# A change to a kernel

A Trainium2 kernel in raw Bass. Each change is traced through the code before it is run; then its result is given, and at the end why.

## The inputs

From the reference program:

~~~python
D_MODEL = 1024
BATCH = 1
SEQ = 1024
DEPTH = 1
DEC_BATCH = 8
DEC_SEQ = 16
PAST_LEN = 256
CHUNK = 64
HEAD_DIM = 64
D_MIX = D_MODEL
D_FOX = D_MIX // 4
H_FOX = D_FOX // HEAD_DIM
D_BAND = D_MIX // 4
H_BAND = D_BAND // HEAD_DIM
D_LRU = D_MIX // 2
LRU_BLOCKS = 8
LRU_BW = D_LRU // LRU_BLOCKS
LRU_CONV = 4
RGLRU_C = 8.0
BAND_PREV = 8
BAND_LEN = (BAND_PREV + 1) * CHUNK
BAND_KEEP = BAND_PREV * CHUNK
REL_CLIP = 128
N_REL = REL_CLIP + CHUNK
D_FF = 3 * D_MODEL
FFN_CONV = 3
FOX_QBLOCK = 128
RMS_EPS = 1e-6
NEG_INF = -1e30
ATTN_SCALE = HEAD_DIM ** -0.5
SPLIT_SIZES = (D_FOX, D_FOX, D_FOX, H_FOX, D_LRU, D_LRU, D_BAND, D_BAND, D_BAND)
N_IN = 3 * D_FOX + H_FOX + 2 * D_LRU + 3 * D_BAND
kernel_name = 'hybrid_streaming_encoder_step'
~~~

The reference program's inputs, by name, type and shape:

~~~text
x_prompt: float32 [1, 1024, 1024]
x_sample: float32 [8, 16, 1024]
cache_fox_k: float32 [1, 8, 256, 4, 64]
cache_fox_v: float32 [1, 8, 256, 4, 64]
cache_fox_logf: float32 [1, 8, 256, 4]
cache_band_k: float32 [1, 8, 256, 4, 64]
cache_band_v: float32 [1, 8, 256, 4, 64]
state_lru_h: float32 [1, 8, 512]
state_lru_conv: float32 [1, 8, 3, 512]
state_ffn_conv: float32 [1, 8, 2, 3072]
norm_g: float32 [1, 4, 1024]
w_in: float32 [1, 1024, 2564]
b_forget: float32 [1, 4]
lru_conv_w: float32 [1, 4, 512]
lru_conv_b: float32 [1, 512]
lru_wa: float32 [1, 8, 64, 64]
lru_ba: float32 [1, 512]
lru_wx: float32 [1, 8, 64, 64]
lru_bx: float32 [1, 512]
lru_lambda: float32 [1, 512]
rel_bias: float32 [1, 4, 192]
w_out: float32 [1, 1024, 1024]
w_up: float32 [1, 1024, 6144]
ffn_conv_w: float32 [1, 3, 3072]
ffn_conv_b: float32 [1, 3072]
w_down: float32 [1, 3072, 1024]
~~~

## The kernel

This version passes the check below. Parts that the changes do not touch are left out, as marked.

~~~python
import itertools
from contextlib import ExitStack
import concourse.bass as bass
from concourse import mybir
F32 = mybir.dt.float32
F32R = mybir.dt.float32r
BF16 = mybir.dt.bfloat16
ALU = mybir.AluOpType
ACT = mybir.ActivationFunctionType
AX = mybir.AxisListType
P = 128
D = 1024
KD = D // P
SEQ = 1024
NPT = SEQ // P
NS, TS = 8, 16
T = SEQ + NS * TS
NT = T // P
CW = T // 3
# ... lines 20 to 27 left out
FT = DFF // P
PW = CW
KH = KD // 2
NSTEPS_D = 3 * FT
NREL = 192
BANDW = 640
# ... lines 34 to 37 left out
SK = PAST + TS
# ... lines 39 to 41 left out
FH = FCONV - 1
FPAD = FH + SEQ + NS * (FH + TS)
FW = FPAD - FH
# ... lines 45 to 68 left out
    for j, after in enumerate(GATES_AFTER):
# ... lines 70 to 97 left out
STEPS = attention_steps()
# ... lines 99 to 111 left out
W_OUT_ORDER = (8, 4, 1, 2, 5, 0, 3, 6, 7)
# ... lines 113 to 151 left out
B_CHAIN, B_P2, B_P3, B_P5, B_CG, B_P4, B_CV = 0, 1, 2, 3, 4, 6, 7
GATE, S2, S1, S4, S3, VAL = range(1, 7)
# ... lines 154 to 160 left out
        self.eng, self.sem, self.base, self.n = eng, sem, 0, 0
# ... lines 162 to 165 left out
def encoder_step(nc, i, o):
    with ExitStack() as ctx:
        def sb(name, shape, dt=F32, stack=ctx):
            return stack.enter_context(nc.sbuf_tensor(name, shape, dt))
        def sem(name):
            return ctx.enter_context(nc.semaphore(name))
# ... lines 172 to 177 left out
        stat = sb("stat", [P, 320])
        logf = sb("logf", [P, NT, H])
        with ExitStack() as s:
            act_hi = sb("act_hi", [P, KD, T], F32R, s)
            act_lo = sb("act_lo", [P, KD, T], F32R, s)
# ... lines 183 to 199 left out
        with ExitStack() as s:
# ... lines 201 to 203 left out
        with ExitStack() as s:
            w_hi = sb("w_hi", [P, 3, 2048], F32R, s)
            w_lo = sb("w_lo", [P, 3, 2048], F32R, s)
        with ExitStack() as s:
            cache_k_low = sb("cache_k_low", [P, NS // 2, 2, DH], F32, s)
            cum_b = sb("cum_b", [P, H, SEQ], F32, s)
# ... lines 210 to 222 stand in the diff
        def raw_half(r):
            return raw_all[:, 1040 * (r % 2):1040 * (r % 2 + 1)] if r // 2 == FV else raw[:, r % 2, :]
        with ExitStack() as s:
            x_in = sb("x_in", [P, 3, D], F32, s)
            y_in = sb("y_in", [P, 2, D], F32, s)
# ... lines 228 to 239 stand in the diff
            xpad = sb("xpad", [P, LPAD], F32, s)
            xconv = sb("xconv", [P, LW], F32, s)
            gate_r = sb("gate_r", [P, LW], F32, s)
            gate_i = sb("gate_i", [P, LW], F32, s)
            stage = sb("stage", [P, 2, 3, DH], F32, s)
        with ExitStack() as s:
# ... lines 246 to 252 left out
        with ExitStack() as s:
            sb("probs_gap", [P, 2 * 2048], F32, s)
            early_hi = sb("early_hi", [P, KD, P], F32R, s)
            early_lo = sb("early_lo", [P, KD, P], F32R, s)
        with ExitStack() as s:
            wx_hi = sb("wx_hi", [P, 2048], F32R, s)
            wx_lo = sb("wx_lo", [P, 2048], F32R, s)
            y2 = sb("y2", [P, D], F32, s)
            x1 = sb("x1", [P, D], F32, s)
            x_res = sb("x_res", [P, D], F32, s)
# ... lines 263 to 268 stand in the diff
        cache_cum = probs_t[0:H * NS, 1, 0:PAST]
        new_cum = probs_t[0:H, 1, PAST:PAST + P]
        rel_rows = k_rows[:, 0:6, :].rearrange("p a b -> p (a b)").rearrange("p (h c) -> p h c", h=H)
        state_rows = probs_t[:, 1, 512:1024]
        PS = ctx.enter_context(nc.psum_tensor("PS", [P, 8, 512], F32))
# ... lines 274 to 277 left out
        f_dram = nc.dram_tensor("f_scratch", [DFF, T], F32, kind="Internal").ap()
# ... lines 279 to 304 left out
        EPSC = 32
        RMIN, RSUM, RINV = 34, 38, 42
        SS1, SS2, SS3 = 48, 57, 66
# ... lines 308 to 320 left out
        dve_step = sem("dve_step")
# ... lines 322 to 326 left out
        lo_ready = sem("lo_ready")
# ... lines 328 to 380 left out
        mixed = sem("mixed")
        mix_sq = sem("mix_sq")
        x1_ready = sem("x1_ready")
        x1_sq = sem("x1_sq")
        y2_ready = sem("y2_ready")
        y2_turned = sem("y2_turned")
        x1_stored = sem("x1_stored")
        h2_hi = sem("h2_hi")
        h2_lo = sem("h2_lo")
        t2_ready = sem("t2_ready")
        t4_ready = sem("t4_ready")
        t_hi_ready = sem("t_hi_ready")
        t_lo_ready = sem("t_lo_ready")
# ... lines 394 to 399 stand in the diff
        cg_done = sem("cg_done")
        p6_done = sem("p6_done")
        p5_done = sem("p5_done")
        p3_done = sem("p3_done")
        p4_done = sem("p4_done")
        p7_done = sem("p7_done")
        cv_done = sem("cv_done")
        p1_done = sem("p1_done")
        p1_copied = sem("p1_copied")
# ... lines 409 to 419 left out
        dw_loaded = [sem("dw_loaded0"), sem("dw_loaded1")]
        f_loaded = [sem("f_loaded0"), sem("f_loaded1")]
        dw_hi_ready = sem("dw_hi_ready")
        f_hi_ready = sem("f_hi_ready")
        down_lo_ready = sem("down_lo_ready")
        step_done = sem("step_done")
# ... lines 426 to 439 left out
        MIX_AHEAD = 3
# ... lines 441 to 448 left out
        def mixed_banks(t):
            if t == 0:
                return 0
            return 6 if t % 2 == 0 else 2
# ... lines 453 to 476 left out
        def keys_of(n):
            st = STEPS[n]
            if st[0] == "kt":
                return kt_s[:, 2 * st[1]:2 * st[1] + 2, :, :].rearrange("p b t c -> p (b t c)"), 1024
# ... lines 481 to 504 stand in the diff
            assert NO % 2 == 1 and STEPS[n] == ("kf", n)
            if n < 2:
                return PS[:, (6, 4)[n]:(8, 6)[n], :].rearrange("p b c -> p (b c)")
# ... lines 508 to 513 left out
        def _(sp):
# ... lines 515 to 519 left out
            sp.dma_start(gains[:, 0, :], i["norm_g"][0, 0:1, :].to_broadcast([P, D])).then_inc(gain_loaded, 16)
# ... lines 521 to 524 left out
            def load_in(r):
                c0 = UNITS[r // 2][1]
                k0 = 4 * (r % 2)
# ... lines 528 to 550 left out
            for q in range(8):
                r = R_OUT + q
                h, k0 = q // 4, 2 * (q % 4)
# ... lines 554 to 566 left out
            def load_up_val(j, c0):
                sp.dma_start(raw[:, 1, :].rearrange("p (k c) -> p k c", k=KD),
                             w_up[:, c0].rearrange("(k p) c -> p k c", p=P)).then_inc(up_val_loaded, 16)
# ... lines 570 to 573 left out
            for t in range(NT):
                if t == 0:
                    sp.wait_ge(att_out_used, outputs_until(LAST["sb"]))
                else:
                    sp.wait_ge(x1_ready, t)
                sp.dma_start(x_res[:, :], rows_of(xp, xs, W_OUT_ORDER[t])).then_inc(res_loaded, 16)
            sp.wait_ge(y2_ready, NT)
            sp.dma_start(gains[:, 0, :], i["norm_g"][0, 3:4, :].to_broadcast([P, D])).then_inc(gain3_loaded, 16)
            def load_next_up(j):
                sp.wait_ge(up_lo_ready, j * 6 + GATE)
                sp.wait_ge(sums_ready, j * 4 + 4)
                load_up_gate(j + 1, bass.ds(j * P + P, P))
                sp.wait_ge(up_lo_ready, j * 6 + VAL)
                load_up_val(j + 1, bass.ds(j * P + (DFF + P), P))
            def store_f(j):
                sp.wait_ge(f_ready, j + 1)
                sp.dma_start(f_dram[bass.ds(j * P, P), :], f_out[:, :]).then_inc(f_stored, 16)
# ... lines 591 to 595 left out
            def load_down(n):
                tiles, k = divmod(n, FT)
                if n == 0:
                    sp.wait_ge(up_lo_ready, (FT - 1) * 6 + GATE)
                    sp.wait_ge(sums_ready, 4 * FT)
                elif n == 1:
                    sp.wait_ge(up_lo_ready, (FT - 1) * 6 + VAL)
# ... lines 603 to 610 stand in the diff
                  .then_inc(f_loaded[n % 2], 16)
            def store_y(t):
# ... lines 613 to 615 left out
            for n in range(NSTEPS_D):
# ... lines 617 to 619 left out
                if n == X1_BACK_AT[0]:
                    sp.wait_ge(x1_stored, 16 * NT)
# ... lines 622 to 632 left out
        def _(pool):
# ... lines 634 to 654 left out
            for slot, row, src in loads:
                pool.dma_start(chan_rows[row:row + src.shape[0], slot, :], src).then_inc(chan_loaded, 16)
# ... lines 657 to 744 left out
            def fourth_operand(t, n):
                pool.wait_ge(t2_ready, n + 1)
                left = mix[:, KH:KD, t * P:(t + 1) * P]
                pool.tensor_tensor(left, mix[:, KH:KD, PW + t * P:PW + (t + 1) * P], left, ALU.subtract)\
                    .then_inc(t4_ready, 1)
            made = 0
            def store_x1(t):
                pool.wait_ge(x1_ready, t + 1)
                pool.dma_start(rows_of(yp, ys, W_OUT_ORDER[t]), x1[:, :]).then_inc(x1_stored, 16)
            for t in range(NT - 1):
                store_x1(t)
                if t >= 1 and is_second(t - 1):
# ... lines 757 to 763 stand in the diff
                pool.tensor_tensor(sum_of("s1"), w21, w22, ALU.add).then_inc(sums_ready, 1)
                pool.wait_ge(sums_ready, j * 4 + 1)
# ... lines 766 to 775 stand in the diff
            pool.wait_ge(ffn_rows_ready, 6)
            pool.dma_start(o["ffn_conv_p"].rearrange("l b k c -> (l b k) c"), ffn_rows[0:FH, :]).then_inc(stored, 16)
# ... lines 778 to 780 left out
        def _(act):
            step = Chain(act, act_step)
            def norm_hi(t):
                act.wait_ge(x_turned, t + 1)
                act.activation(act_hi[:, :, t * P:(t + 1) * P], turned_x(t), ACT.Copy).then_inc(hi_ready, 1)
            def split_hi(r, dst):
                act.wait_ge(raw_loaded[r % 2], 16 * (r // 2 + 1))
                act.activation(dst, raw_half(r), ACT.Copy).then_inc(w_hi_ready, 1)
# ... lines 789 to 802 left out
            for t in range(NT):
# ... lines 804 to 807 left out
                step(act.activation(square0[:, :], x_in[:, t % 3, :], ACT.Square,
                                    accum_out=stat[:, SS0 + t:SS0 + t + 1]))
                act.activation(stat[:, RM0 + t:RM0 + t + 1], stat[:, SS0 + t:SS0 + t + 1], ACT.Sqrt,
                               scale=1.0 / D, bias=stat[:, EPSC:EPSC + 1]).then_inc(rms_ready, 1)
# ... lines 812 to 829 left out
            for n, (kind, u, j) in enumerate(OUTS):
# ... lines 831 to 833 left out
                elif kind == "x":
                    act.wait_ge(out_done, n + 1)
                    act.activation(mix[:, MIX_OF_X[j], :].rearrange("p (b c) -> p b c", b=3), banks[:, :, 0:CW],
                                   ACT.Copy).then_inc(out_used, 1)
# ... lines 838 to 850 left out
                elif kind in ("gate_r", "gate_i"):
# ... lines 852 to 859 left out
                    act.activation((gate_r, gate_i)[g][:, :].rearrange("p (b c) -> p b c", b=3),
                                   banks[:, :, 0:LW // 3], ACT.Sigmoid, bias=lru_const(5 + g, j)).then_inc(out_used, 1)
                    if g:
# ... lines 863 to 868 left out
                        act.activation(xpad[:, 0:LW], xpad[:, 0:LW], ACT.Sqrt).then_inc(root_ready, 1)
# ... lines 870 to 879 left out
                elif kind in ("fq", "bq"):
                    act.wait_ge(conv_ready, LT)
                    act.wait_ge(out_done, n + 1)
                    act.activation(mix[:, (0 if kind == "fq" else 6) + j, :].rearrange("p (b c) -> p b c", b=3),
                                   banks[:, :, 0:CW], ACT.Copy, scale=QS).then_inc(out_used, 1)
                    if kind == "fq" and j == 0:
                        act.wait_ge(state_turned, 1)
                        act.activation(state_rows[0:36, :], PS[0:36, 7, :], ACT.Copy).then_inc(rows_ready, 1)
# ... lines 888 to 913 left out
            def exponent(n):
# ... lines 915 to 917 left out
                act.activation(p_r, p_r, ACT.Exp, scale=-1.0, bias=stat[:, RMIN + r % 4:RMIN + r % 4 + 1],
                               accum_out=stat[:, RSUM + r % 4:RSUM + r % 4 + 1]).then_inc(exp_ready, 1)
# ... lines 920 to 925 left out
            def mix_hi(i):
                source, hi, _ = mix_parts(i)
                act.activation(hi, source, ACT.Copy).then_inc(hi_ready, 1)
# ... lines 929 to 936 left out
            for m in range(NUNIT):
# ... lines 938 to 947 left out
                if m == EARLY_HI_AT:
                    act.wait_ge(att_out_used, outputs_until(LAST["sb"]))
                    mix_hi(0)
                if m in OUT_SPLITS:
                    out_split(OUT_SPLITS.index(m))
            act.wait_ge(scores_ready, NSTEP)
            act.wait_ge(att_out, NOUT - 2)
            mix_hi(1)
            act.wait_ge(att_out_used, NOUT)
            for t in range(2, MIX_AHEAD):
                mix_hi(t)
            def part_hi(source, dst):
# ... lines 960 to 966 stand in the diff
            def val_hi(j):
# ... lines 968 to 973 stand in the diff
                act.wait_ge(y2_turned, i + 1)
                t = W_OUT_ORDER[i]
                c0, k0 = t * P, KH if is_right(t) else 0
                turned = PS[:, 4:6, :].rearrange("p b (k c) -> p (b k) c", c=P)
                if t < 6 and not is_second(i):
                    act.activation(mix[:, :, c0:c0 + P], turned, ACT.Copy)
                elif is_left(t):
                    act.activation(mix[:, KH:KD, c0:c0 + P], turned[:, KH:KD, :], ACT.Copy)
# ... lines 982 to 1015 stand in the diff
                act.activation(gate_pad[:, FH + SEQ:].rearrange("p (b c) -> p b c", b=NS)[:, :, FH:],
                               PS[:, B_CG, SEQ - 2 * PW:PW].rearrange("p (b c) -> p b c", b=NS), ACT.Copy)\
                    .then_inc(gate_evac, 1)
            def copy_p1(j):
                act.wait_ge(p1_done, j + 1)
                act.activation(gate_pad[:, FH:FH + PW], PS[:, B_CHAIN, 0:PW], ACT.Copy).then_inc(p1_copied, 1)
            def copy_u2(j):
                act.wait_ge(p6_done, j + 1)
                act.activation(gate_pad[:, FH + PW:FH + 2 * PW], PS[:, B_CHAIN, 0:PW], ACT.Copy).then_inc(u2_copied, 1)
            def copy_u3(j):
                act.wait_ge(p7_done, j + 1)
                act.activation(val_sum[:, PW:2 * PW], PS[:, B_CHAIN, 0:PW], ACT.Copy).then_inc(u3_copied, 1)
            def up_tile(j, last):
# ... lines 1029 to 1031 left out
                copy_p1(j)
                gate_right(j)
                if not last:
                    gate_hi(j + 1)
                copy_u2(j)
                if not last:
                    sum_hi(j + 1, "s2", 2)
                    act.wait_ge(p5_done, j + 1)
# ... lines 1040 to 1045 stand in the diff
                if not last:
                    sum_hi(j + 1, "s3", 4)
# ... lines 1048 to 1066 stand in the diff
            sum_hi(1, "s2", 2)
            sum_hi(1, "s1", 1)
            sum_hi(1, "s4", 3)
            gelu(0)
            sum_hi(1, "s3", 4)
# ... lines 1072 to 1088 stand in the diff
                   .then_inc(ffn_rows_ready, 1)
            def square_out(t):
                tiles, i = divmod(t, 3)
                if i < 2:
                    act.wait_ge(down_done, 2 * tiles + i + 1)
                else:
                    act.wait_ge(step_done, FT * (tiles + 1))
                b0 = down_banks(t)
                step(act.activation(square3[:, :], PS[:, b0:b0 + 2, :].rearrange("p b c -> p (b c)"), ACT.Square,
# ... lines 1098 to 1104 stand in the diff
                down_hi(n)
                if n in STATE_ROWS_AT:
                    ffn_rows_out(STATE_ROWS_AT.index(n))
            def square_half(h):
# ... lines 1109 to 1111 left out
                return act.activation(square3[:, 0:512], PS[:, down_banks(NT - 1) + h, :], ACT.Square,
                                      accum_out=stat[:, SS3 + NT - 1:SS3 + NT])
# ... lines 1114 to 1117 left out
            act.activation(stat[:, SS3 + NT - 1:SS3 + NT], stat[:, SS3 + NT - 1:SS3 + NT], ACT.Sqrt, scale=1.0 / D,
                           bias=stat[:, SS3 + NT:SS3 + NT + 1]).then_inc(f_sq, 1)
        @block.vector
        def _(dve):
            step = Chain(dve, dve_step)
            def subtract(out, a, hi):
                return dve.tensor_tensor(out, a, hi.bitcast(F32), ALU.subtract)
# ... lines 1125 to 1136 left out
            def norm_lo(t):
                dve.wait_ge(hi_ready, t + 1)
                cols = slice(t * P, (t + 1) * P)
                subtract(act_lo[:, :, cols], turned_x(t), act_hi[:, :, cols]).then_inc(lo_ready, 1)
            def split_lo(r, hi, lo):
                dve.wait_ge(w_hi_ready, r + 1)
                subtract(lo, raw_half(r), hi).then_inc(w_lo_ready, 1)
            def split_unit_half(u, half):
                split_lo(2 * u + half, unit_half(w_hi_all, u, half), unit_half(w_lo_all, u, half))
            dve.memset(stat[:, EPSC:EPSC + 1], EPS).then_inc(eps_ready, 1)
# ... lines 1147 to 1168 left out
            def lru_conv(j):
                x = mix[:, MIX_OF_X[j], :]
                dve.wait_ge(out_used, OUTS.index(("x", 1 + j // 2, j)) + 1)
# ... lines 1172 to 1186 left out
            def lru_scan(j):
# ... lines 1188 to 1198 left out
                dve.wait_ge(out_used, OUTS.index(("y", 3 + j // 2, j)) + 1)
# ... lines 1200 to 1280 left out
            def take_scores(n):
# ... lines 1282 to 1295 left out
                if st[0] == "sf":
                    w, bias = SK, fox_bias_s[:, st[1], :]
                elif st[0] == "sb":
                    w, bias = SK, band_bias_s[:, :]
                elif st[0] == "pf":
                    w = P * key_blocks(st)[1]
                    bias = cum_b[:, st[1], 0:w]
                else:
                    w = P * key_blocks(st)[1]
                    bias = band_bias[:, st[1], BANDW - w:BANDW]
                if r >= 4:
                    dve.wait_ge(probs_turned, r - 3)
                dve.tensor_tensor_reduce(out=probs_of(r)[:, 0:w], in0=src[:, 0:w], in1=bias, scale=1.0, scalar=START,
                                         op0=ALU.add, op1=ALU.min,
                                         accum_out=stat[:, RMIN + r % 4:RMIN + r % 4 + 1]).then_inc(scores_used[s], 1)
# ... lines 1311 to 1339 left out
            def mix_lo(i):
                source, hi, lo = mix_parts(i)
                dve.wait_ge(hi_ready, NT + i + 1)
                subtract(lo, source, hi).then_inc(lo_ready, 1)
# ... lines 1344 to 1346 left out
            for m in range(NUNIT):
# ... lines 1348 to 1365 left out
                if m in OUT_SPLITS:
                    q = OUT_SPLITS.index(m)
# ... lines 1368 to 1372 left out
            mix_lo(1)
            take_output(NOUT - 1)
            for t in range(2, MIX_AHEAD):
# ... lines 1376 to 1382 stand in the diff
            def val_lo(j):
# ... lines 1384 to 1389 stand in the diff
            def h2_lo_half(i):
                t = W_OUT_ORDER[i]
                c0, k0 = t * P, KH if is_right(t) else 0
                turned = PS[:, 4:6, :].rearrange("p b (k c) -> p (b k) c", c=P)
                dve.wait_ge(h2_hi, i + 1)
                if is_second(i) and is_left(t):
                    left, right = mix[:, 0:KH, c0:c0 + P], mix[:, 0:KH, c0 + PW:c0 + PW + P]
                    low = mix[:, KH:KD, c0 + PW:c0 + PW + P]
                    step(dve.tensor_tensor(left, right, turned[:, 0:KH, :], ALU.subtract))
                    step(dve.tensor_tensor(right, low, right, ALU.subtract))
                    dve.tensor_tensor(low, low, left, ALU.subtract).then_inc(t2_ready, 1)
                ins = subtract(act_lo[:, k0:, c0:c0 + P], turned[:, k0:, :], act_hi[:, k0:, c0:c0 + P])
                if is_second(i) and is_right(t):
                    left = mix[:, 0:KH, c0 - PW:c0 - PW + P]
                    step(dve.tensor_tensor(left, turned[:, 0:KH, :], left, ALU.subtract))
                    dve.tensor_tensor(mix[:, KH:KD, c0:c0 + P], turned[:, KH:KD, :], left, ALU.subtract)\
                       .then_inc(t2_ready, 1)
                    right = mix[:, 0:KH, c0:c0 + P]
                    ins = dve.tensor_tensor(right, turned[:, KH:KD, :], right, ALU.subtract)
                ins.then_inc(h2_lo, 1)
            for t in range(NT):
                if t + MIX_AHEAD < NT:
# ... lines 1412 to 1417 stand in the diff
                step(dve.reciprocal(inv, inv))
                if t == 0:
# ... lines 1420 to 1436 stand in the diff
                out = gate_pad[:, FH:FH + PW]
                dve.tensor_tensor(out, out, PS[:, B_P2, 0:PW], ALU.add).then_inc(left_summed, 1)
            def right_sum(j):
                dve.wait_ge(u2_copied, j + 1)
                dve.wait_ge(p5_done, j + 1)
                out = gate_pad[:, FH + PW:FH + 2 * PW]
                dve.tensor_tensor(out, out, PS[:, B_P5, 0:PW], ALU.add).then_inc(right_summed, 1)
            def right_rest(j):
                dve.wait_ge(p3_done, j + 1)
                dve.wait_ge(right_summed, j + 1)
                out = gate_pad[:, FH + PW:FH + 2 * PW]
                dve.tensor_tensor(out, out, PS[:, B_P3, 0:PW], ALU.add).then_inc(gate_summed, 1)
            def val_sums(j):
# ... lines 1450 to 1452 left out
                dve.tensor_tensor(out, out, PS[:, B_P5, 0:PW], ALU.add).then_inc(val_taken, 1)
            fpitch = FH + TS
            pads = gate_pad[:, FH + SEQ:FPAD].rearrange("p (b c) -> p b c", b=NS)
            def convolve(j):
# ... lines 1457 to 1465 left out
                dve.scalar_tensor_tensor(gate_conv[:, :], gate_pad[:, 2:2 + FW], ffn_const[:, bass.ds(j + 2 * FT, 1)],
                                         gate_conv[:, :], ALU.mult, ALU.add).then_inc(fconv_ready, 1)
# ... lines 1468 to 1482 left out
            def up_tile(j, last):
# ... lines 1484 to 1489 left out
                if not last:
                    gate_lo(j + 1)
                    sum_lo(j + 1, "s2", S2)
                right_sum(j)
                if not last:
# ... lines 1495 to 1516 stand in the diff
            val_sums(0)
            convolve(0)
            gate_lo(1)
            sum_lo(1, "s2", S2)
            sum_lo(1, "s1", S1)
            sum_lo(1, "s4", S4)
            sum_lo(1, "s3", S3)
# ... lines 1524 to 1526 left out
            with dve.Fori(2, FT - 1) as j:
                step.base, step.n = j * steps_of_tile + (before - 2 * steps_of_tile), 0
                up_tile(j, False)
# ... lines 1530 to 1540 stand in the diff
                step(dve.reciprocal(inv, inv))
                if t == 0:
                    dve.wait_ge(gain3_loaded, 16)
# ... lines 1544 to 1554 left out
            for n in range(NSTEPS_D):
                if n == 2:
                    dve.wait_ge(f_stored, 16 * (FT - 1))
                    make_f(FT - 1)
# ... lines 1559 to 1565 stand in the diff
                    dve.tensor_scalar(stat[:, SS3 + NT:SS3 + NT + 1], stat[:, SS3 + NT - 1:SS3 + NT], 1.0 / D, EPS,
                                      ALU.mult, ALU.add).then_inc(half_bias, 1)
                finish(t)
        @block.tensor
        def _(pe):
# ... lines 1571 to 1573 left out
            acts = (act_hi, act_lo)
# ... lines 1575 to 1584 left out
            def turn_x(t):
                pe.wait_ge(y_ready, t + 1)
                if t >= 2:
                    pe.wait_ge(lo_ready, t - 1)
# ... lines 1589 to 1591 left out
            def fk_tile(t):
                pe.wait_ge(w_lo_ready, 2)
                pe.wait_ge(lo_ready, t + 1)
# ... lines 1595 to 1615 left out
            pe.wait_ge(lo_ready, 1)
# ... lines 1617 to 1628 left out
            pe.wait_ge(lo_ready, NT)
# ... lines 1630 to 1720 left out
            def prompt_scores(m):
# ... lines 1722 to 1724 left out
                k0, nk = key_blocks(STEPS[2 * m])
# ... lines 1726 to 1784 left out
            def values(v):
# ... lines 1786 to 1799 left out
                if st[0][0] == "p":
                    vals = v_f if st[0] == "pf" else v_b
                    k0, nk = key_blocks(st)
# ... lines 1803 to 1833 left out
            def early_product(n):
                for piece in range(early_done[0], early_done[0] + n):
                    h, k0, m = 1 - piece // 6, 4 * (piece // 3 % 2), piece % 3
# ... lines 1837 to 1847 left out
                    if piece == 11:
                        last.then_inc(mixed, 1)
# ... lines 1850 to 1867 left out
            def turn_y2(t):
                pe.wait_ge(y2_ready, t + 1)
                if t >= 1:
                    pe.wait_ge(h2_lo, t)
# ... lines 1872 to 1875 left out
            for t in range(1, NT):
                c0 = W_OUT_ORDER[t] * P
                pe.wait_ge(lo_ready, NT + t + 1)
                if t >= 2:
                    pe.wait_ge(x1_ready, t - 1)
# ... lines 1881 to 1886 left out
                last.then_inc(mixed, 1)
                turn_y2(t - 1)
            def product(bank, weight, moving, start=True, stop=True):
                for m, (wp, xp) in enumerate(((0, 0), (0, 1), (1, 0))):
                    for k in range(KH):
                        last = pe.matmul(PS[:, bank, 0:PW], up_weight(weight, wp)[:, k, :], moving(xp)[:, k, :],
                                         start=start and m == 0 and k == 0, stop=stop and m == 2 and k == KH - 1,
                                         skip_group_check=bank == B_CHAIN)
                return last
            def h2_block(k0, c0):
                return lambda part: acts[part][:, k0:k0 + KH, c0:c0 + PW]
            def t_block(name):
                return lambda part: t_part(name, part)
            def left_products(j, first):
                pe.wait_ge(up_lo_ready, j * 6 + GATE)
                product(B_CHAIN, "w11", h2_block(0, 0)).then_inc(p1_done, 1)
                if not first:
                    pe.wait_ge(val_taken, j)
                product(B_P2, "w12", h2_block(KH, 0)).then_inc(p2_done, 1)
            def cg_product():
                product(B_CG, "w11", h2_block(0, 2 * PW), stop=False)
                product(B_CG, "w12", h2_block(KH, 2 * PW), start=False).then_inc(cg_done, 1)
            def p6_product(j):
                pe.wait_ge(p1_copied, j + 1)
                pe.wait_ge(up_lo_ready, j * 6 + S2)
                product(B_CHAIN, "s2", t_block("t2"), start=False).then_inc(p6_done, 1)
            def p5_product(j):
                pe.wait_ge(up_lo_ready, j * 6 + S1)
                product(B_P5, "s1", t_block("t1")).then_inc(p5_done, 1)
            def p3_product(j):
                pe.wait_ge(up_lo_ready, j * 6 + S4)
                product(B_P3, "s4", h2_block(KH, PW)).then_inc(p3_done, 1)
            def p4_product(j):
                pe.wait_ge(up_lo_ready, j * 6 + VAL)
                product(B_P4, "w22", t_block("t4")).then_inc(p4_done, 1)
            def p7_product(j):
                pe.wait_ge(u2_copied, j + 1)
                product(B_CHAIN, "s3", t_block("t3"), start=False).then_inc(p7_done, 1)
            def cv_product():
                product(B_CV, "w21", h2_block(0, 2 * PW), stop=False)
                product(B_CV, "w22", h2_block(KH, 2 * PW), start=False).then_inc(cv_done, 1)
            def up_tile(j):
# ... lines 1929 to 1934 left out
                p3_product(j)
                p4_product(j)
                p7_product(j)
                pe.wait_ge(f_ready, j)
# ... lines 1939 to 1957 stand in the diff
            with pe.Fori(1, FT) as j:
                up_tile(j)
            def turn_states(c):
# ... lines 1961 to 1964 left out
                for k in range(4):
                    last = turn(PS[0:18, 6 + c % 2, k * P:(k + 1) * P], ffn_state[:, 4 * c + k, :])
                last.then_inc(ffn_turned, 1)
            def down_step(n):
                tiles, k = divmod(n, FT)
                pe.wait_ge(down_lo_ready, 2 * n + 2)
# ... lines 1971 to 1983 left out
                last.then_inc(step_done, 1)
            def last_steps():
                pe.wait_ge(down_lo_ready, 2 * NSTEPS_D)
# ... lines 1987 to 2035 left out
~~~

## The check

Each version is built for the chip and then run in the instruction-level simulator with its race detector on. The run must end, and the outputs must be finite and agree with the reference within bounds. A version can fail by a data race, a semaphore race, a deadlock, NaN or inf, wrong values, a read of memory that it has not written, or a refusal by the build. The simulator fills memory that was never written with NaN and refuses most reads of bytes that still belong to an earlier tile.

## Change 1, to the kernel above

~~~diff
--- before.py
+++ after.py
@@ -210,13 +210,16 @@
             kt_s = sb("kt_s", [P, NS, 2, PAST], F32, s)
             cache_k_high = sb("cache_k_high", [P, NS // 2, 2, DH], F32, s)
         with ExitStack() as s:
-            t_split = sb("t_split", [P, 4, 2, KH, PW], F32R, s)
+            t34_hi = sb("t34_hi", [P, 2, KH, PW], F32R, s)
+            gate_pad = sb("gate_pad", [P, FPAD], F32, s)
+            gate_conv = sb("gate_conv", [P, FW], F32, s)
+            val_sum = sb("val_sum", [P, 2 * PW], F32, s)
+            f_out = sb("f_out", [P, T], F32, s)
+            ffn_state = sb("ffn_state", [P, FT, 18], F32, s)
+            f_raw = sb("f_raw", [P, 2, PW], F32, s)
+            f_split = sb("f_split", [P, 4, 2, PW], F32R, s)
         with ExitStack() as s:
-            dw_1 = sb("dw_1", [P, 1, 2, D], F32R, s)
-            f_raw = sb("f_raw", [P, 2, PW], F32, s)
-            sb("f_gap", [P, 256], F32, s)
-            f_split = sb("f_split", [P, 4, 2, PW], F32R, s)
-            dw_23 = sb("dw_23", [P, 2, 2, D], F32R, s)
+            dw_2 = sb("dw_2", [P, 2, D], F32R, s)
         sb("region_w", [P, 2 * 3 * 2048 + 224])
         raw_all = sb("raw", [P, 2 * 1040])
         raw = raw_all[:, 16:16 + 2048].rearrange("p (s c) -> p s c", s=2)
@@ -228,12 +231,9 @@
             square0 = sb("square0", [P, D], F32, s)
             chan_rows = sb("chan_rows", [P, 6, P], F32, s)
         with ExitStack() as s:
-            gate_pad = sb("gate_pad", [P, FPAD], F32, s)
-            gate_conv = sb("gate_conv", [P, FW], F32, s)
-            val_sum = sb("val_sum", [P, 2 * PW], F32, s)
-            f_out = sb("f_out", [P, T], F32, s)
-            ffn_state = sb("ffn_state", [P, FT, 18], F32, s)
-            dw_0 = sb("dw_0", [P, 1, 2, D], F32R, s)
+            mix_r = sb("mix_r", [P, KD, T], F32R, s)
+        with ExitStack() as s:
+            dw_3 = sb("dw_3", [P, 2, D], F32R, s)
         mix = sb("mix", [P, KD, T])
         with ExitStack() as s:
             gate_w = sb("gate_w", [P, 2, LT, P], F32, s)
@@ -263,6 +263,9 @@
         with ExitStack() as s:
             up_sum = sb("up_sum", [P, 4, KH * P], F32, s)
             up_split = sb("up_split", [P, 5, 2, KH * P], F32R, s)
+        with ExitStack() as s:
+            dw_0 = sb("dw_0", [P, 2, D], F32R, s)
+            dw_1 = sb("dw_1", [P, 2, D], F32R, s)
         cum_rows = probs[0:H, 0, 0:SEQ]
         one_rows = probs[0:H * NS, 1, 0:SEQ]
         restart_rows = probs[0:H, 1, PAST:PAST + P]
@@ -394,6 +397,8 @@
         up_gate_loaded = sem("up_gate_loaded")
         up_val_loaded = sem("up_val_loaded")
         sums_ready = sem("sums_ready")
+        w22_hi_ready = sem("w22_hi_ready")
+        w22_lo_ready = sem("w22_lo_ready")
         up_hi_ready = sem("up_hi_ready")
         up_lo_ready = sem("up_lo_ready")
         p2_done = sem("p2_done")
@@ -481,24 +486,30 @@
             cols, w = (slice(0, SEQ), SEQ) if st[1] < 2 else (slice(SEQ, T), P)
             return (kt_f if st[0] == "kf" else kt_b)[:, st[1] % 2, cols], w
         def up_weight(name, part):
-            if name in ("w11", "w12", "w21"):
-                c0 = PW + P * ("w11", "w12", "w21").index(name)
-                return (act_hi, act_lo)[part][:, 0:KH, c0:c0 + P]
-            return up_split[:, ("s2", "s1", "s4", "s3", "w22").index(name), part, :].rearrange("p (k c) -> p k c", k=KH)
+            if name in ("w11", "w12"):
+                k0, c0 = KH * ("w11", "w12").index(name), 2 * PW + P * part
+                return mix_r[:, k0:k0 + KH, c0:c0 + P]
+            if name == "s2":
+                return mix_r[:, KH * part:KH * (part + 1), 2 * PW + 2 * P:T]
+            return up_split[:, ("s1", "s4", "w21", "s3", "w22").index(name), part, :].rearrange("p (k c) -> p k c", k=KH)
         def gate_weights(part):
-            return (act_hi, act_lo)[part][:, 0:KH, PW:PW + 2 * P].rearrange("p k (s c) -> p s k c", s=2)
+            return mix_r[:, :, 2 * PW + P * part:2 * PW + P * (part + 1)]
         raw_gate = raw[:, 0, :].rearrange("p (s k c) -> p s k c", s=2, k=KH)
+        raw_gate_rows = raw[:, 0, :].rearrange("p (k c) -> p k c", k=KD)
         raw_val = raw[:, 1, :].rearrange("p (s k c) -> p s k c", s=2, k=KH)
         def sum_of(name):
             return up_sum[:, ("s1", "s2", "s4", "s3").index(name), :].rearrange("p (k c) -> p k c", k=KH)
-        def t_source(name):
+        def t_source(name, buffer=mix):
             k0, c0 = {"t1": (0, 0), "t4": (KH, 0), "t3": (0, PW), "t2": (KH, PW)}[name]
-            return mix[:, k0:k0 + KH, c0:c0 + PW]
+            return buffer[:, k0:k0 + KH, c0:c0 + PW]
         def t_part(name, part):
-            return t_split[:, ("t2", "t1", "t4", "t3").index(name), part, :, :]
+            if part == 1:
+                return t_source(name, mix_r)
+            if name in ("t1", "t2"):
+                return (act_hi, act_lo)[("t1", "t2").index(name)][:, 0:KH, PW:2 * PW]
+            return t34_hi[:, ("t3", "t4").index(name), :, :]
         def down_weight(n, part):
-            slot = n % 4
-            return (dw_0[:, 0], dw_1[:, 0], dw_23[:, 0], dw_23[:, 1])[slot][:, part, :]
+            return (dw_0, dw_1, dw_2, dw_3)[n % 4][:, part, :]
         def last_columns(t):
             return [slice(0, D)] if t < NT - 1 else [slice(0, 512), slice(512, D)]
         def first_keys(n):
@@ -603,8 +614,6 @@
                 else:
                     sp.wait_ge(down_lo_ready, 2 * (n - 1))
                 sp.dma_start(raw[:, n % 2, :], w_down[k * P:(k + 1) * P, :]).then_inc(dw_loaded[n % 2], 16)
-                if n == 0:
-                    sp.wait_ge(p6_done, FT)
                 if n < FT:
                     sp.wait_ge(f_stored, 16 * (k + 1))
                 sp.dma_start(f_raw[:, n % 2, :], f_dram[k * P:(k + 1) * P, tiles * PW:(tiles + 1) * PW])\
@@ -757,7 +766,7 @@
                     fourth_operand(W_OUT_ORDER[t - 1] % 3, made)
                     made += 1
             assert made == 3
-            def weight_sums(j):
+            def weight_sums(j, between=None):
                 w11, w12, w21, w22 = raw_gate[:, 0], raw_gate[:, 1], raw_val[:, 0], raw_val[:, 1]
                 pool.wait_ge(up_gate_loaded, j * 16 + 16)
                 pool.wait_ge(up_val_loaded, j * 16 + 16)
@@ -766,10 +775,11 @@
                 pool.tensor_tensor(sum_of("s2"), sum_of("s1"), w11, ALU.subtract).then_inc(sums_ready, 1)
                 pool.wait_ge(sums_ready, j * 4 + 2)
                 pool.tensor_tensor(sum_of("s4"), w12, sum_of("s2"), ALU.subtract).then_inc(sums_ready, 1)
+                if between:
+                    between()
                 pool.tensor_tensor(sum_of("s3"), w11, w21, ALU.subtract).then_inc(sums_ready, 1)
             pool.wait_ge(mixed, NT)
-            weight_sums(0)
-            store_x1(NT - 1)
+            weight_sums(0, lambda: store_x1(NT - 1))
             with pool.Fori(1, FT) as j:
                 pool.wait_ge(up_lo_ready, j * 6 + (S3 - 6))
                 weight_sums(j)
@@ -960,7 +970,7 @@
                 return act.activation(dst, source, ACT.Copy)
             def gate_hi(j):
                 act.wait_ge(up_gate_loaded, j * 16 + 16)
-                part_hi(raw_gate, gate_weights(0)).then_inc(up_hi_ready, 1)
+                part_hi(raw_gate_rows, gate_weights(0)).then_inc(up_hi_ready, 1)
             def sum_hi(j, name, made):
                 act.wait_ge(sums_ready, j * 4 + made)
                 part_hi(sum_of(name), up_weight(name, 0)).then_inc(up_hi_ready, 1)
@@ -968,6 +978,11 @@
                 act.wait_ge(up_val_loaded, j * 16 + 16)
                 part_hi(raw_val[:, 0], up_weight("w21", 0))
                 part_hi(raw_val[:, 1], up_weight("w22", 0)).then_inc(up_hi_ready, 1)
+            def w22_hi():
+                act.wait_ge(up_val_loaded, 16)
+                part_hi(raw_val[:, 1], up_weight("w22", 0)).then_inc(w22_hi_ready, 1)
+            def w21_hi():
+                part_hi(raw_val[:, 0], up_weight("w21", 0)).then_inc(up_hi_ready, 1)
             def t_operand_hi(name):
                 part_hi(t_source(name), t_part(name, 0)).then_inc(t_hi_ready, 1)
             def h2_half(i):
@@ -982,34 +997,19 @@
                 elif is_right(t):
                     act.activation(mix[:, 0:KH, c0:c0 + P], turned[:, 0:KH, :], ACT.Copy)
                 act.activation(act_hi[:, k0:, c0:c0 + P], turned[:, k0:, :], ACT.Copy).then_inc(h2_hi, 1)
-            for t in range(NT):
-                s0 = mixed_banks(t)
-                if t + MIX_AHEAD < NT:
-                    mix_hi(t + MIX_AHEAD)
-                if t == NT - 1:
-                    act.wait_ge(mixed, max(W_OUT_ORDER.index(q) for q in (3, 4)) + 1)
-                    gate_hi(0)
-                if t >= 1:
-                    act.wait_ge(x1_stored, 16 * t)
-                    act.wait_ge(y2_ready, t)
-                act.wait_ge(mixed, t + 1)
-                step(act.activation(x1[:, :], PS[:, s0:s0 + 2, :].rearrange("p b c -> p (b c)"), ACT.Square,
-                                    accum_out=stat[:, SS1 + t:SS1 + t + 1]))
-                act.activation(stat[:, SS1 + t:SS1 + t + 1], stat[:, SS1 + t:SS1 + t + 1], ACT.Sqrt, scale=1.0 / D,
-                               bias=stat[:, EPSC:EPSC + 1]).then_inc(mix_sq, 1)
-                if t >= 1:
-                    h2_half(t - 1)
-                if t == NT - 1:
-                    act.wait_ge(t2_ready, 3)
-                    act.wait_ge(mixed, NT)
-                    t_operand_hi("t1")
-                act.wait_ge(x1_ready, t + 1)
-                step(act.activation(y2[:, :], x1[:, :], ACT.Square, accum_out=stat[:, SS2 + t:SS2 + t + 1]))
-                act.activation(stat[:, SS2 + t:SS2 + t + 1], stat[:, SS2 + t:SS2 + t + 1], ACT.Sqrt, scale=1.0 / D,
-                               bias=stat[:, EPSC:EPSC + 1]).then_inc(x1_sq, 1)
-            act.wait_ge(h2_lo, max(W_OUT_ORDER.index(q) for q in (3, 4, 5)) + 1)
-            t_operand_hi("t3")
-            sum_hi(0, "s1", 1)
+            def down_hi(n):
+                if n >= 4:
+                    act.wait_ge(step_done, n - 3)
+                elif n == 0:
+                    act.wait_ge(up_lo_ready, (FT - 1) * 6 + S3)
+                elif n == 1:
+                    act.wait_ge(p3_done, FT)
+                elif n == 2:
+                    act.wait_ge(p7_done, FT)
+                act.wait_ge(dw_loaded[n % 2], 16 * (n // 2 + 1))
+                act.activation(down_weight(n, 0), raw[:, n % 2, :], ACT.Copy).then_inc(dw_hi_ready, 1)
+                act.wait_ge(f_loaded[n % 2], 16 * (n // 2 + 1))
+                act.activation(f_split[:, n % 4, 0, :], f_raw[:, n % 2, :], ACT.Copy).then_inc(f_hi_ready, 1)
             def gate_right(j):
                 act.wait_ge(cg_done, j + 1)
                 act.activation(gate_pad[:, FH + 2 * PW:FH + SEQ], PS[:, B_CG, 0:SEQ - 2 * PW], ACT.Copy)
@@ -1040,6 +1040,8 @@
                     sum_hi(j + 1, "s1", 1)
                     act.wait_ge(p3_done, j + 1)
                     sum_hi(j + 1, "s4", 3)
+                else:
+                    down_hi(0)
                 act.wait_ge(f_ready, j)
                 copy_u3(j)
                 gelu(j)
@@ -1048,19 +1050,47 @@
             def gelu(j):
                 act.wait_ge(fconv_ready, j + 1)
                 act.activation(gate_conv[:, :], gate_conv[:, :], ACT.Gelu_apprx_tanh).then_inc(gelu_ready, 1)
-            t_operand_hi("t2")
-            sum_hi(0, "s2", 2)
-            act.wait_ge(t_lo_ready, 2)
-            copy_p1(0)
-            h2_half(NT - 1)
-            act.wait_ge(t_lo_ready, 3)
-            copy_u2(0)
+            for t in range(NT):
+                s0 = mixed_banks(t)
+                if t + MIX_AHEAD < NT:
+                    mix_hi(t + MIX_AHEAD)
+                if t == NT - 1:
+                    act.wait_ge(lo_ready, 2 * NT)
+                    gate_hi(0)
+                    act.wait_ge(mixed, max(W_OUT_ORDER.index(q) for q in (3, 4, 5)) + 1)
+                    act.wait_ge(t2_ready, 3)
+                    t_operand_hi("t1")
+                    t_operand_hi("t2")
+                if t >= 1:
+                    act.wait_ge(x1_stored, 16 * t)
+                    act.wait_ge(y2_ready, t)
+                act.wait_ge(mixed, t + 1)
+                step(act.activation(x1[:, :], PS[:, s0:s0 + 2, :].rearrange("p b c -> p (b c)"), ACT.Square,
+                                    accum_out=stat[:, SS1 + t:SS1 + t + 1]))
+                act.activation(stat[:, SS1 + t:SS1 + t + 1], stat[:, SS1 + t:SS1 + t + 1], ACT.Sqrt, scale=1.0 / D,
+                               bias=stat[:, EPSC:EPSC + 1]).then_inc(mix_sq, 1)
+                if t == NT - 1:
+                    sum_hi(0, "s1", 1)
+                if t >= 1:
+                    h2_half(t - 1)
+                if t == NT - 1:
+                    copy_p1(0)
+                    sum_hi(0, "s2", 2)
+                    sum_hi(0, "s4", 3)
+                act.wait_ge(x1_ready, t + 1)
+                step(act.activation(y2[:, :], x1[:, :], ACT.Square, accum_out=stat[:, SS2 + t:SS2 + t + 1]))
+                act.activation(stat[:, SS2 + t:SS2 + t + 1], stat[:, SS2 + t:SS2 + t + 1], ACT.Sqrt, scale=1.0 / D,
+                               bias=stat[:, EPSC:EPSC + 1]).then_inc(x1_sq, 1)
             act.wait_ge(t4_ready, 3)
             t_operand_hi("t4")
-            sum_hi(0, "s4", 3)
+            w22_hi()
+            copy_u2(0)
+            act.wait_ge(h2_lo, max(W_OUT_ORDER.index(q) for q in (3, 4, 5)) + 1)
+            t_operand_hi("t3")
             act.wait_ge(x1_stored, 16 * NT)
             sum_hi(0, "s3", 4)
-            val_hi(0)
+            h2_half(NT - 1)
+            w21_hi()
             copy_u3(0)
             gate_right(0)
             gate_hi(1)
@@ -1072,17 +1102,6 @@
             with act.Fori(1, FT - 1) as j:
                 up_tile(j, False)
             up_tile(FT - 1, True)
-            def down_hi(n):
-                if n >= 4:
-                    act.wait_ge(step_done, n - 3)
-                elif n == 0:
-                    act.wait_ge(p5_done, FT)
-                elif n >= 2:
-                    act.wait_ge(p7_done, FT)
-                act.wait_ge(dw_loaded[n % 2], 16 * (n // 2 + 1))
-                act.activation(down_weight(n, 0), raw[:, n % 2, :], ACT.Copy).then_inc(dw_hi_ready, 1)
-                act.wait_ge(f_loaded[n % 2], 16 * (n // 2 + 1))
-                act.activation(f_split[:, n % 4, 0, :], f_raw[:, n % 2, :], ACT.Copy).then_inc(f_hi_ready, 1)
             def ffn_rows_out(c):
                 act.wait_ge(ffn_turned, c + 1)
                 act.activation(ffn_rows[0:18, c * 512:(c + 1) * 512], PS[0:18, 6 + c % 2, :], ACT.Copy)\
@@ -1098,7 +1117,7 @@
                                     accum_out=stat[:, SS3 + t:SS3 + t + 1]))
                 act.activation(stat[:, SS3 + t:SS3 + t + 1], stat[:, SS3 + t:SS3 + t + 1], ACT.Sqrt, scale=1.0 / D,
                                bias=stat[:, EPSC:EPSC + 1]).then_inc(f_sq, 1)
-            for n in range(NSTEPS_D):
+            for n in range(1, NSTEPS_D):
                 if n in (FT + 3, 2 * FT + 3):
                     for t in range(3 * (n // FT - 1), 3 * (n // FT)):
                         square_out(t)
@@ -1376,7 +1395,7 @@
                 mix_lo(t)
             def gate_lo(j):
                 dve.wait_ge(up_hi_ready, j * 6 + GATE)
-                subtract(gate_weights(1), raw_gate, gate_weights(0)).then_inc(up_lo_ready, 1)
+                subtract(gate_weights(1), raw_gate_rows, gate_weights(0)).then_inc(up_lo_ready, 1)
             def sum_lo(j, name, count):
                 dve.wait_ge(up_hi_ready, j * 6 + count)
                 subtract(up_weight(name, 1), sum_of(name), up_weight(name, 0)).then_inc(up_lo_ready, 1)
@@ -1384,6 +1403,12 @@
                 dve.wait_ge(up_hi_ready, j * 6 + VAL)
                 subtract(up_weight("w21", 1), raw_val[:, 0], up_weight("w21", 0))
                 subtract(up_weight("w22", 1), raw_val[:, 1], up_weight("w22", 0)).then_inc(up_lo_ready, 1)
+            def w22_lo():
+                dve.wait_ge(w22_hi_ready, 1)
+                subtract(up_weight("w22", 1), raw_val[:, 1], up_weight("w22", 0)).then_inc(w22_lo_ready, 1)
+            def w21_lo():
+                dve.wait_ge(up_hi_ready, VAL)
+                subtract(up_weight("w21", 1), raw_val[:, 0], up_weight("w21", 0)).then_inc(up_lo_ready, 1)
             def t_operand_lo(name, count):
                 dve.wait_ge(t_hi_ready, count)
                 subtract(t_part(name, 1), t_source(name), t_part(name, 0)).then_inc(t_lo_ready, 1)
@@ -1412,6 +1437,9 @@
                     mix_lo(t + MIX_AHEAD)
                 if t == NT - 1:
                     gate_lo(0)
+                    t_operand_lo("t1", 1)
+                    dve.wait_ge(t4_ready, 3)
+                    t_operand_lo("t2", 2)
                 s0 = mixed_banks(t)
                 dve.wait_ge(mix_sq, t + 1)
                 inv = stat[:, SS1 + t:SS1 + t + 1]
@@ -1420,17 +1448,25 @@
                     dve.wait_ge(gain2_loaded, 32)
                 step(dve.scalar_tensor_tensor(x1[:, :], PS[:, s0:s0 + 2, :].rearrange("p b c -> p (b c)"), inv,
                                               gains[:, 0, :], ALU.mult, ALU.mult))
+                if t == NT - 1:
+                    sum_lo(0, "s1", 2)
                 dve.wait_ge(res_loaded, 16 * (t + 1))
                 dve.tensor_tensor(x1[:, :], x1[:, :], x_res[:, :], ALU.add).then_inc(x1_ready, 1)
-                if t >= 1:
+                if t == NT - 1:
+                    sum_lo(0, "s2", 3)
+                    sum_lo(0, "s4", 4)
+                elif t >= 1:
                     h2_lo_half(t - 1)
-                if t == NT - 1:
-                    t_operand_lo("t1", 1)
                 dve.wait_ge(x1_sq, t + 1)
                 inv = stat[:, SS2 + t:SS2 + t + 1]
                 step(dve.reciprocal(inv, inv))
                 dve.scalar_tensor_tensor(y2[:, :], x1[:, :], inv, gains[:, 1, :], ALU.mult, ALU.mult)\
                    .then_inc(y2_ready, 1)
+            def down_lo(n):
+                dve.wait_ge(dw_hi_ready, n + 1)
+                subtract(down_weight(n, 1), raw[:, n % 2, :], down_weight(n, 0)).then_inc(down_lo_ready, 1)
+                dve.wait_ge(f_hi_ready, n + 1)
+                subtract(f_split[:, n % 4, 1, :], f_raw[:, n % 2, :], f_split[:, n % 4, 0, :]).then_inc(down_lo_ready, 1)
             def left_sum(j):
                 dve.wait_ge(p1_copied, j + 1)
                 dve.wait_ge(p2_done, j + 1)
@@ -1495,22 +1531,22 @@
                     sum_lo(j + 1, "s1", S1)
                 right_rest(j)
                 convolve(j)
-                if not last:
+                if last:
+                    down_lo(0)
+                else:
                     sum_lo(j + 1, "s4", S4)
                 val_sums(j)
                 if not last:
                     sum_lo(j + 1, "s3", S3)
-            t_operand_lo("t3", 2)
-            sum_lo(0, "s1", S2)
+            t_operand_lo("t4", 3)
+            w22_lo()
+            h2_lo_half(NT - 2)
             dve.memset(gate_pad[:, 0:FH], 0.0)
             left_sum(0)
-            t_operand_lo("t2", 3)
-            sum_lo(0, "s2", S1)
+            sum_lo(0, "s3", 5)
+            t_operand_lo("t3", 4)
             h2_lo_half(NT - 1)
-            t_operand_lo("t4", 4)
-            sum_lo(0, "s4", S4)
-            sum_lo(0, "s3", S3)
-            val_lo(0)
+            w21_lo()
             history(0)
             right_sum(0)
             right_rest(0)
@@ -1530,11 +1566,6 @@
                 assert step.n == steps_of_tile
             step.base, step.n = 0, before + (FT - 3) * steps_of_tile
             up_tile(FT - 1, True)
-            def down_lo(n):
-                dve.wait_ge(dw_hi_ready, n + 1)
-                subtract(down_weight(n, 1), raw[:, n % 2, :], down_weight(n, 0)).then_inc(down_lo_ready, 1)
-                dve.wait_ge(f_hi_ready, n + 1)
-                subtract(f_split[:, n % 4, 1, :], f_raw[:, n % 2, :], f_split[:, n % 4, 0, :]).then_inc(down_lo_ready, 1)
             def finish(t):
                 dve.wait_ge(f_sq, t + 1)
                 inv, b0 = stat[:, SS3 + t:SS3 + t + 1], down_banks(t)
@@ -1559,7 +1590,8 @@
                 if n in (FT + 3, 2 * FT + 3):
                     for t in range(3 * (n // FT - 1), 3 * (n // FT)):
                         finish(t)
-                down_lo(n)
+                if n:
+                    down_lo(n)
             for t in range(6, NT):
                 if t == NT - 1:
                     dve.wait_ge(half_sq, 1)
@@ -1939,19 +1971,23 @@
                 cv_product()
             pe.wait_ge(h2_lo, NT - 2)
             left_products(0, True)
-            pe.wait_ge(x1_ready, NT)
+            pe.wait_ge(x1_ready, NT - 1)
+            pe.wait_ge(t_lo_ready, 1)
+            pe.wait_ge(up_lo_ready, 2)
+            product(B_P5, "s1", t_block("t1")).then_inc(p5_done, 1)
             pe.wait_ge(t_lo_ready, 2)
-            pe.wait_ge(up_lo_ready, S2)
-            product(B_P5, "s1", t_block("t1")).then_inc(p5_done, 1)
+            pe.wait_ge(p1_copied, 1)
+            pe.wait_ge(up_lo_ready, 3)
+            product(B_CHAIN, "s2", t_block("t2"), start=False).then_inc(p6_done, 1)
+            p3_product(0)
             turn_y2(NT - 1)
             pe.wait_ge(t_lo_ready, 3)
-            pe.wait_ge(p1_copied, 1)
-            pe.wait_ge(up_lo_ready, S1)
-            product(B_CHAIN, "s2", t_block("t2"), start=False).then_inc(p6_done, 1)
-            p3_product(0)
+            pe.wait_ge(w22_lo_ready, 1)
+            product(B_P4, "w22", t_block("t4")).then_inc(p4_done, 1)
             pe.wait_ge(t_lo_ready, 4)
-            p4_product(0)
+            pe.wait_ge(up_lo_ready, S3)
             p7_product(0)
+            pe.wait_ge(up_lo_ready, VAL)
             pe.wait_ge(h2_lo, NT)
             cg_product()
             cv_product()
~~~

### Trace

Step 1. Hunks in order.
- 210: `t_split` becomes `t34_hi`; gate_pad, gate_conv, val_sum, f_out, ffn_state, f_raw and f_split join that region; `dw_2` overlays it.
- 228: `mix_r` and `dw_3` overlay `mix`.
- 263: `dw_0`, `dw_1` overlay `up_sum`/`up_split`.
- 394: two w22 semaphores.
- 481: `up_weight`, `gate_weights`, `t_part`, `down_weight` remapped.
- 603: `p6_done` wait on SP removed.
- 757, 766: `store_x1(NT - 1)` moves between s4 and s3.
- 960 to 1098: ACT prologue reordered; `down_hi(0)` moves into the last up tile.
- 1376 to 1559: DVE matched to it; `h2_lo_half(NT - 2)` moves behind the loop.
- 1939: PE prologue reordered.

Step 2. Space and shapes. The new second region holds 3072+1170+1168+768+1152+432+768+3072 = 11602 floats, taking FT = 24, against 12288 for `t_split` alone. `gate_weights(part)` is [P, 8, 128], the same shape as `raw_gate_rows`. w11 and w12 are its rows 0:4 and 4:8; s2 sits in columns 1024:1152. Shapes agree.

Step 3. Does `gate_hi(0)` overwrite live mix data in columns 768:1152? `mix_lo` is the last reader, and its increments run to 2*NT; ACT issues `act.wait_ge(lo_ready, 2 * NT)` first. `h2_half` writes mix only for tiles below 6. Closed.

Step 4. T operands. t1 and t2 hi go to rows 0:4, columns 384:768 of act_hi/act_lo. The right-hand tiles write only rows KH: there. The mixed products of tiles 3, 4, 5 end at index 6, and ACT waits for mixed >= 7. The lo parts overwrite mix in place. Pool's `fourth_operand` reads t2, and DVE waits `t4_ready, 3` before the t2 lo. Pool's third `fourth_operand` comes at t=7 after x1_ready 8 and t2_ready 3, both made by DVE at t=7, so there is no cycle.

Step 5. Counts for tile 0. ACT makes up_hi: gate 1, s1 2, s2 3, s4 4, s3 5, w21 6. DVE waits 1, 2, 3, 4, 5, 6 in that order. PE waits 1 (w11/w12), 2 (s1), 3 (s2), S4=4, S3=5, VAL=6. t_hi and t_lo run t1, t2, t4, t3 on both engines; PE wants 1, 2, 3, 4. All match.

Step 6. PSUM. p5 in bank 3 and p3 in bank 2 follow mixed t=7 in banks 2, 3. `pe.wait_ge(x1_ready, NT - 1)` is 8, which DVE gives after its t=7 read; that read itself followed ACT's square. Bank 6 (p4) held mixed t=8; `turn_y2(NT - 1)` stands before it and waits for y2_ready 9. Banks 4 and 5 are rewritten only at h2_lo 8, which DVE now gives after the loop, and that needs only h2_hi 8, t_hi 3 and w22_hi. None of these depends on the new turn.

Step 7. Overlay of `up_split`. The earlier group is wx_hi 0:2048, wx_lo 2048:4096, y2 4096:5120, x1 5120:6144, x_res 6144:7168. The up group is up_sum 0:2048, then slots of 1024 floats: s1 2048, s4 3072, w21 4096 (y2), s3 5120 (x1), w22 6144 (x_res). Both groups total 7168 floats. The `x1_stored` wait before s3 fits this layout.

Step 8. w22 on x_res: the last reader is DVE's add, which gives x1_ready 9. ACT waited for `x1_ready, t + 1` = 9 in its last trip. Closed. w21 on y2: `w21_hi()` follows `h2_half(NT - 1)`, whose `act.wait_ge(y2_turned, i + 1)` = 9 puts PE's read before it. Closed.

Step 9. s3 on x1: who reads x1 last? The readers are ACT's own square, the store, and DVE's `dve.scalar_tensor_tensor(y2[:, :], x1[:, :], inv, ...)`, which gives y2_ready 9. The old order had `h2_half(NT - 1)`, with y2_turned 9, before `sum_hi(0, "s3", 4)`; PE gives that only after y2_ready 9. The new order puts `h2_half(NT - 1)` after s3.
What ACT waits for between its x1_sq 9 and the s3 write:
- `t4_ready, 3`: Pool, from t=7.
- `up_val_loaded, 16`: a load.
- `p6_done, 1` in `copy_u2(0)`: PE before `turn_y2(8)`; its inputs are t_lo 2, p1_copied 1 and up_lo 3. DVE gives up_lo 3 in `sum_lo(0, "s2", 3)`, before it even waits for x1_sq 9.
- `h2_lo` >= index of tile 3 + 1 = 7: given at DVE t=7.
- `x1_stored, 16 * NT`: needs x1_ready 9 and the store.
- `sums_ready` 4: Pool after issuing the store.
None follows the y2 instruction on DVE. The loop shows the order is needed: each next square into x1 has `act.wait_ge(y2_ready, t)` before it.

Step 10. Could the engines order it alone? The architecture overview of the Trainium skill says each engine has its own instruction stream and synchronizes only through semaphores. DVE's read of x1 and ACT's write of s3 hi (floats 5120:5632, the first half of x1) are therefore unordered. In time ACT has several copies and a store completion to pass first, so values would usually survive; no edge makes that certain.

Step 11. Remaining places. dw_0 covers up_sum and waits for S3 of tile 23. dw_1 covers s1/s4 and waits p3_done FT. dw_2 covers t34_hi and waits p7_done FT, which follows p4. dw_3 follows dw_2 on ACT. For `down_hi(0)` before the last gelu, the load needs f_stored 16, and DVE's `make_f(FT - 1)` comes only at n == 2, so no cycle shows. SP's lines 617 to 619 and the ffn_state writes are left out.

Step 12. The counts, banks and other overlays hold. The one fault found is the lost y2_turned/y2_ready edge before ACT writes s3 over x1. It is present on every schedule as a missing order, though the values are probably right. The forecast is that the race detector reports ACT's s3 write against DVE's read of x1; the remaining doubt is a detector that sees only overlaps in simulated time.

Verdict before the run: it fails with a data race (chance of passing: 17 in 100).

### Result

The version failed with a data race.

~~~text
RaceCondition: Single-core race (core 0)
WRITE(up_split) without proper synchronization with prior op READ(x1) which is DVE instruction #636, but this WRITE is only synchronized with DVE instructions through #633.
Prior Instruction I-3123 : DVE TensorScalarPtr wait:S[dve_step]>=196 out=[dt.float32@y2_set:[[1024, 128], [1, 1024]]] in=[dt.float32@x1_set:[[1024, 128], [1, 1024]], dt.float32@stat_set+65:[[320, 128], [1, 1]], dt.float32@gains_set+1024:[[2048, 128], [1, 1024]]] op0=AluOpType.mult reverse0=False op1=AluOpType.mult reverse1=False apply_transpose=False is_tensor_scalar_addr=False is_scalar_tensor_tensor=True is_tensor_tensor_scan=False negate_second_output=False  update:S[y2_ready]++1
Current Instruction I-1463 : ACT Activation wait:S[sums_ready]>=4 out=[dt.float32r@up_split_set+3072:[[5120, 128], [1, 512]]] in=[dt.float32@up_sum_set+1536:[[2048, 128], [1, 512]], 0, 1, 0] func=ActivationFunctionType.Copy  update:S[up_hi_ready]++1
~~~

## Trying a fix

Step 9 found this: DVE #636, the read of `x1` that raises `y2_ready`, is unordered before ACT's `s3` write at `up_split+3072`; ACT is synchronized only through #633. ACT must wait for `y2_ready` 9 there; a wait keeps the new order of `h2_half(NT - 1)`.

~~~diff
--- before.py
+++ after.py
@@ -1089,4 +1089,5 @@
             t_operand_hi("t3")
             act.wait_ge(x1_stored, 16 * NT)
+            act.wait_ge(y2_ready, NT)
             sum_hi(0, "s3", 4)
             h2_half(NT - 1)
~~~

The ninth `y2_ready` follows DVE's last read of `x1`, so the `s3` write becomes ordered after it. DVE needs only `x1_sq` 9 for that, which ACT gives earlier, so no cycle arises. `w21` and `w22` already have their edges. The remaining risk is a second fault hidden behind this one, most likely in left-out lines such as the `ffn_state` writes into its new region. Chance of passing: 77 in 100.

The patched version passed the check.

The run confirms that the added wait cures the race and that `ffn_state` brings no second fault in the simulator; the patched version was not run on a chip. The forecast's "DVE needs only `x1_sq` 9" is too narrow: `up_hi_ready` 3 and 4 come first, also already given by ACT. The s3 write behind `h2_half(NT - 1)` would serve too, untested.

## Why change 1 failed

The deciding rule is in the Trainium skill's architecture overview: engines are ordered only by semaphores. Before the change `h2_half(NT - 1)` stood ahead of the s3 write, and its wait for `y2_turned` carried the order. So did ACT's waits for `t_lo_ready` 2 and 3, which the change removes: in the old order DVE gave both counts after its `y2` instruction. `x1_stored` covers the store's read of `x1` and what came before `x1_ready` 9, but not DVE's later read. A chip is exposed to the same missing order: if ACT ran ahead, part of `y2` would be built from weight bits; how often was not measured.

The trace in hindsight. The forecast before the run of change 1 was right, and by the reported cause. Step 9 decided it, by listing every wait of ACT between `x1_sq` 9 and the s3 write; step 7 supplied the overlay, and its s3 offset 5120 agrees with the message's `up_split_set+3072` behind 2048 floats. Both steps hold.

Step 10's remark that values would usually survive is a guess, not run. Step 11 leaves SP lines and the `ffn_state` writes unseen; the patched version, which adds only the wait, settles those doubts for the simulator.

To carry over. When a wait, or a call that carries one, is removed or moved behind a write into overlaid memory, list all accesses to the old tensor and check that the remaining order covers each of them; a completed store covers its own read and what was ordered before it, not another engine's later read.
